# A change to a kernel

A Trainium2 kernel in raw Bass. Each change is traced through the code before it is run; then its result is given, and at the end why.

## The inputs

From the reference program:

~~~python
D_MODEL = 1024
BATCH = 1
SEQ = 512
DEPTH = 1
DEC_BATCH = 8
DEC_SEQ = 1
PAST_LEN = 4096
PAGE_SIZE = 128
N_META = 16
POOL_WIDTH = D_MODEL // 2
POOL_WINDOWS = (2, 4, 8, 16)
N_POOL_GROUPS = len(POOL_WINDOWS)
POOL_GROUP = POOL_WIDTH // N_POOL_GROUPS
POOL_STATE = max(POOL_WINDOWS) - 1
HEAD_DIM = 64
N_HEADS = (D_MODEL // 2) // HEAD_DIM
N_KV_HEADS = 2
GQA_GROUP = N_HEADS // N_KV_HEADS
ATTN_WIDTH = N_HEADS * HEAD_DIM
KV_WIDTH = N_KV_HEADS * HEAD_DIM
MIX_WIDTH = POOL_WIDTH + ATTN_WIDTH
IN_WIDTH = POOL_WIDTH + ATTN_WIDTH + 2 * KV_WIDTH
WINDOW = 128
BLOCK = 128
ROPE_DIM = HEAD_DIM // 4
ROPE_THETA = 500000.0
D_FF = ((8 * D_MODEL // 3 + 127) // 128) * 128
EPS = 1e-6
SCALE = HEAD_DIM ** -0.5
NEG_INF = -1e30
kernel_name = 'hymba_pool_swa_sink_macaron_step'
_drawn_inputs = setup_inputs
def setup_inputs(seed: int = 0) -> dict:
    key = jax.random.key(seed)
    ks = jax.random.split(key, 24)
    nrm = lambda k, shape, scale: scale * jax.random.normal(k, shape, jnp.float32)
    gain = lambda k, shape: 1.0 + 0.05 * jax.random.normal(k, shape, jnp.float32)
    n_win = min(WINDOW, PAST_LEN)
    return {
        'x_prompt': nrm(ks[0], (BATCH, SEQ, D_MODEL), 1.0),
        'x_sample': nrm(ks[1], (DEC_BATCH, DEC_SEQ, D_MODEL), 1.0),
        'state_pool': nrm(ks[2], (DEPTH, DEC_BATCH, POOL_STATE, POOL_WIDTH), 1.0),
        'cache_k': nrm(ks[3], (DEPTH, DEC_BATCH, n_win, N_KV_HEADS, HEAD_DIM), 1.0),
        'cache_v': nrm(ks[4], (DEPTH, DEC_BATCH, n_win, N_KV_HEADS, HEAD_DIM), 1.0),
        'meta_tokens': nrm(ks[5], (N_META, D_MODEL), 1.0),
        'ffn1_norm': gain(ks[6], (DEPTH, D_MODEL)),
        'ffn1_w_gate': nrm(ks[7], (DEPTH, D_MODEL, D_FF), D_MODEL ** -0.5),
        'ffn1_w_up': nrm(ks[8], (DEPTH, D_MODEL, D_FF), D_MODEL ** -0.5),
        'ffn1_w_down': nrm(ks[9], (DEPTH, D_FF, D_MODEL), D_FF ** -0.5),
        'mix_norm': gain(ks[10], (DEPTH, D_MODEL)),
        'w_in': nrm(ks[11], (DEPTH, D_MODEL, IN_WIDTH), D_MODEL ** -0.5),
        'q_norm': gain(ks[12], (DEPTH, HEAD_DIM)),
        'k_norm': gain(ks[13], (DEPTH, HEAD_DIM)),
        'attn_sinks': nrm(ks[14], (DEPTH, N_HEADS), 1.0),
        'pool_w': nrm(ks[15], (DEPTH, N_POOL_GROUPS, POOL_GROUP, POOL_GROUP), POOL_GROUP ** -0.5),
        'pool_scale': gain(ks[16], (DEPTH, POOL_WIDTH)),
        'w_out': nrm(ks[17], (DEPTH, MIX_WIDTH, D_MODEL), MIX_WIDTH ** -0.5),
        'ffn2_norm': gain(ks[18], (DEPTH, D_MODEL)),
        'ffn2_w_gate': nrm(ks[19], (DEPTH, D_MODEL, D_FF), D_MODEL ** -0.5),
        'ffn2_w_up': nrm(ks[20], (DEPTH, D_MODEL, D_FF), D_MODEL ** -0.5),
        'ffn2_w_down': nrm(ks[21], (DEPTH, D_FF, D_MODEL), D_FF ** -0.5),
    }
def setup_inputs(seed=0):
    import zlib
    import numpy as np
    out = dict(_drawn_inputs(seed))
    spreads = {}
    factors = {'q_norm': 8.0, 'attn_sinks': 8.0, 'ffn2_norm': 3.401}
    for name, (base, spread) in spreads.items():
        noise = np.random.default_rng([zlib.crc32(name.encode()), seed]).standard_normal(out[name].shape)
        drawn = base * np.exp(spread * noise) if base else spread * noise
        out[name] = __import__('jax').numpy.asarray(drawn.astype(out[name].dtype))
    for name, factor in factors.items():
        out[name] = (out[name] * factor).astype(out[name].dtype)
    return out
~~~

## The kernel

This version passes the check below. Parts that the changes do not touch are left out, as marked.

~~~python
import math
from contextlib import ExitStack
import numpy as np
import concourse.bass as bass
from concourse import mybir
ALU = mybir.AluOpType
ACT = mybir.ActivationFunctionType
F32 = mybir.dt.float32
F32R = mybir.dt.float32r
BF16 = mybir.dt.bfloat16
AX = mybir.AxisListType.X
P = 128
D = 1024
KD = D // P
F = 2816
KF = F // P
META, SEQ, NDEC = 16, 512, 8
TP = META + SEQ
NT = TP + NDEC
NH_ALL = NT // 2
NOUT = SEQ + NDEC
NH_OUT = NOUT // 2
HD = 64
HEADS, KVH = 8, 2
GQ = HEADS // KVH
WIN = 128
POOLW = 512
NG = 4
WINDOWS = (2, 4, 8, 16)
STATE = 15
BLKS = 6
PAD = (-META) % P
NBLK = (PAD + TP) // P
QT = SEQ // P
PAST = 4096
ROPE = HD // 4
EPS = 1e-6
SCALE = HD ** -0.5
NEG = -1e30
N_CONST = 9
G_POOL, G_Q, G_K = 3 * KD, 3 * KD + NG, 3 * KD + NG + 1
N_GAIN = G_K + 1
RAW = 4
DOWN_T = KF // 2
A_UNITS, B_UNITS, IN_UNITS, OUT_UNITS = 2 * KF, 2 * KD, 10, KD
U_A1 = 0
U_B1 = U_A1 + A_UNITS
U_IN = U_B1 + B_UNITS
U_OUT = U_IN + IN_UNITS
U_A2 = U_OUT + OUT_UNITS
U_B2 = U_A2 + A_UNITS
U_END = U_B2 + B_UNITS
OUT_LOADS = 3
MIX = ["k", "v", "q0", "q1", "q2", "q3", "u0", "u1", "u2", "u3"]
PAIR_USES = ["k", "v", "q0", "q1", "q2", "q3", "u0", "ck", "st", "u1", "P0", "ss", "u2", "P1",
             "sr", "u3", "P2", "sp", "P3", "so"]
PAIR1 = {"v", "q1", "q3", "ck", "st"}
NORMS = ["ffn1", "mix", "k", "q", "ffn2"]
def raw_counts():
    count, total = [], [0] * RAW
    for u in range(U_END):
        q = U_IN <= u < U_OUT and MIX[u - U_IN][0] == "q"
        total[u % RAW] += OUT_LOADS if U_OUT <= u < U_A2 else KVH if q else 1
        count.append(total[u % RAW])
    return count
def tiles_of(u):
    down = U_B1 <= u < U_IN or U_B2 <= u < U_END
    return DOWN_T if down else KD
def build(nc, a):
# ... lines 70 to 73 left out
    ARENA = (nc.sbuf_usable_end - base) // 32 * 32 - 32
    ctx.enter_context(nc.sbuf_tensor("arena", [P, ARENA // 4], F32))
    def place(name, shape, dt=F32, offset=None):
        size = int(np.prod(shape[1:])) * (2 if dt == BF16 else 4)
        size = (size + 31) // 32 * 32
        o = at[0] if offset is None else offset
        if offset is None:
            at[0] += size
            assert at[0] <= ARENA, (name, at[0])
        return nc.alloc_sbuf_tensor_at(name, list(shape), dt, offset=base + o), o + size
    xT, _ = place("xT", [P, KD, NT])
    xhi_at = at[0]
    xhi, _ = place("xhi", [P, KD, NT], F32R)
    xlo, _ = place("xlo", [P, KD, NT], F32R)
    h_at = at[0]
    hhi, _ = place("hhi", [P, KF, NT], F32R)
    hlo, _ = place("hlo", [P, KF, NT], F32R)
    h_end = at[0]
    raw, _ = place("raw", [P, RAW, DOWN_T, P])
    whi, _ = place("whi", [P, 2, DOWN_T, P], F32R)
    wlo, _ = place("wlo", [P, 2, DOWN_T, P], F32R)
    rstd, _ = place("rstd", [P, NT])
    gate, _ = place("gate", [P, NT])
    act_gate, _ = place("act_gate", [P, NT])
    hid, _ = place("hid", [P, NT])
    sq, _ = place("sq", [P, NT])
    sqsum, _ = place("sqsum", [P, NT])
    ident, _ = place("ident", [P, P])
    ones, _ = place("ones", [P, 1])
    headsel, _ = place("headsel", [P, 2])
    nrm, _ = place("nrm", [P, 2, 2 * BLKS])
    qnrm, _ = place("qnrm", [P, 2, GQ * QT * KVH])
    dnrm, _ = place("dnrm", [HD, 2])
    eps64, _ = place("eps64", [P, 1])
    swap, _ = place("swap", [P, P])
    identb, _ = place("identb", [P, P], BF16)
    maskb, _ = place("maskb", [P, 2, 2 * P], BF16)
    eps, _ = place("eps", [P, 1])
    dsum, _ = place("dsum", [P, NDEC])
    small, _ = place("small", [P, 2, 32])
    gains, _ = place("gains", [P, N_GAIN])
    sink, _ = place("sink", [P, HEADS])
    nsink, _ = place("nsink", [P, HEADS])
    ssink, _ = place("ssink", [HD, 2])
# ... lines 118 to 128 left out
    ck, o = place("ck", [P, NDEC, P], offset=o)
    ckT, _ = place("ckT", [P, NDEC, P], offset=ck_at)
# ... lines 131 to 138 left out
    mhi, o = place("mhi", [P, KD, NOUT], F32R, offset=o)
    mlo, o = place("mlo", [P, KD, NOUT], F32R, offset=o)
    utok, o = place("utok", [32, POOLW], offset=o)
    up, o = place("up", [P, 2, 16 + NT], offset=o)
    wsum, o = place("wsum", [P, 2, 16 + NT], offset=o)
    knrm, _ = place("knrm", [P, BLKS, P], offset=o)
    probT, o = place("probT", [P, 2, GQ * P], offset=o)
    dscoreT, o = place("dscoreT", [P, HD], offset=o)
    dprobT, o = place("dprobT", [P, HD], offset=o)
    dprob, o = place("dprob", [HD, P], offset=o)
    dsmall, o = place("dsmall", [HD, 8], offset=o)
    dzsq, o = place("dzsq", [P, NDEC, GQ], offset=o)
    prob_at = o
    zg, o = place("zg", [P, 2, NT], offset=prob_at)
    zsq, o = place("zsq", [P, 2, NT], offset=o)
    prob, _ = place("prob", [P, 2, GQ, 2 * P], offset=prob_at)
    assert o <= h_end, (o, h_end)
    ytok, o = place("ytok", [P, 2, QT, P], offset=xhi_at)
    ysmp, o = place("ysmp", [NDEC, 2, P], offset=o)
    ybuf, o = place("ybuf", [P, 2, NOUT], offset=o)
    ps = ctx.enter_context(nc.psum_tensor("ps", [P, 8, 512], F32))
    pair = [ps[:, 0:2, :], ps[:, 2:4, :]]
    nsum = ps[:, 4:6, :]
    turn = ps[:, 6:8, :]
    scorebank = [ps[:, 2:4, :], ps[:, 4:6, :]]
    def sem(name):
        return ctx.enter_context(nc.semaphore(name))
# ... lines 166 to 172 left out
    evacuated = sem("evacuated")
# ... lines 174 to 206 left out
    pair_filled = sem("pair_filled")
    summed = sem("summed")
    pooled = sem("pooled")
    phi_ready = sem("phi_ready")
    step = sem("step")
    newk_placed = sem("newk_placed")
    scored = sem("scored")
    nmax_ready = sem("nmax_ready")
    exp_ready = sem("exp_ready")
    prob_ready = sem("prob_ready")
    probs_turned = sem("probs_turned")
    probT_a = sem("probT_a")
    probT_b = sem("probT_b")
    attended = sem("attended")
    ohi_ready = sem("ohi_ready")
    olo_ready = sem("olo_ready")
    dnmax_ready = sem("dnmax_ready")
    dexp_ready = sem("dexp_ready")
    dprob_ready = sem("dprob_ready")
    dohi_ready = sem("dohi_ready")
    y_turned = sem("y_turned")
    y_copied = sem("y_copied")
    y_sent = [sem("y_sent0"), sem("y_sent1")]
    mix_sent = sem("mix_sent")
    E_A1 = 5
    E_B1 = E_A1 + 2 * KF
    E_MIX = E_B1 + KD
    E_OUT = E_MIX + len(PAIR_USES)
# ... lines 235 to 238 left out
    E_USE = {u: E_MIX + i for i, u in enumerate(PAIR_USES)}
    before = {}
    for i, u in enumerate(PAIR_USES):
        prev = [v for v in PAIR_USES[:i] if pair_of[v] == pair_of[u]]
        before[u] = E_USE[prev[-1]] + 1 if prev else E_MIX - 1 + pair_of[u]
    filled = {u: i + 1 for i, u in enumerate(extra)}
    summed_at = {0: 1, 1: 3, 2: 6, 3: 10}
    def up_to(const, slope=0, it=None):
        return const if it is None else const + it * slope
    STAGES = [dict(ua=U_A1, ub=U_B1, ea=E_A1, eb=E_B1, c0=0, n=NH_ALL, f0=0, x0=0, w=(0, 1)),
              dict(ua=U_A2, ub=U_B2, ea=E_A2, eb=E_B2, c0=META, n=NH_OUT, f0=KF, x0=2 * KD, w=(2, 3))]
    def blocks(c0, n):
        return [(h, o) for h in range(2) for o in (0, P, n - P)]
    def halves(tile2d, n):
        return tile2d.rearrange("p (s n) -> p s n", n=n)
# ... lines 254 to 370 left out
    def _(pe):
        def product(c, it, slope, dst, tiles, hi, lo, k0, kall, c0, n, wait_k=None, ks=None):
            if ks is None or ks[0] == 0:
                pe.wait_ge(wlo_ready, up_to(c + 1, slope, it))
            for kk in ks or range(tiles):
                k = k0 + kk
                if wait_k:
                    wait_k(k)
                for w, x in ((whi, hi), (whi, lo), (wlo, hi)):
                    for s in range(2):
                        last = nc.tensor.matmul(
                            dst[:, s, 0:n], w[:, c % 2, kk, :], x[:, k, c0 + s * n:c0 + (s + 1) * n],
                            start=(k == 0 and w is whi and x is hi), stop=(k == kall - 1 and w is wlo))
            if not ks or ks[-1] == tiles - 1:
                last.then_inc(unit_done, 1)
# ... lines 386 to 425 left out
            def x_there(k):
                pe.wait_ge(xlo_ready, s["x0"] + k + 1)
# ... lines 428 to 470 left out
        def project(m, ks=None, wait_k=None):
            name = MIX[m]
            if ks is None or ks[0] == 0:
                pe.wait_ge(evacuated, before[name])
            q = name[0] == "q"
            product(U_IN + m, None, 0, pair[pair_of[name]], KD, xhi, xlo, 0, KD,
                    META if q else 0, NH_OUT if q else NH_ALL, wait_k, ks)
        def rotated(x):
            c0, n = (0, NH_ALL) if x == 0 else (META, NH_OUT)
            pe.wait_ge(zg_ready, x + 1)
            if x >= 1:
                pe.wait_ge(sin_ready, x)
            for s in range(2):
                last = nc.tensor.matmul(turn[:, s, 0:n], swap[:, :], zg[:, x % 2, c0 + s * n:c0 + (s + 1) * n],
                                        start=True, stop=True)
            last.then_inc(rot_filled, 1)
# ... lines 487 to 500 left out
        def q_sums(j):
            if j == 0:
                pe.wait_ge(tok_ready, 2)
            pe.wait_ge(zg_ready, j + 2)
            for t in range(QT):
                c = (j * QT + t) * KVH
                nc.tensor.matmul(nsum[:, 0, c:c + KVH], zsq[:, (j + 1) % 2, META + t * P:META + (t + 1) * P],
                                 headsel[:, :], start=True, stop=True)
            if j == GQ - 1:
                for g in range(KVH):
                    rows = slice(g * HD, (g + 1) * HD)
                    last = nc.tensor.matmul(nsum[g * NDEC * GQ:(g + 1) * NDEC * GQ, 1, 0:1], dzsq[rows, :, :],
                                            headsel[rows, g:g + 1], start=True, stop=True)
                last.then_inc(nsum_filled, 1)
        def x_there(k):
            pe.wait_ge(xlo_ready, KD + k + 1)
        half = [[0, 1, 2, 3], [4, 5, 6, 7]]
# ... lines 518 to 553 left out
        def turn_cache():
            dst = use("ck").rearrange("p s n -> p (s n)")
            pe.wait_ge(mixin_loaded, 16 * 6)
            for b in range(NDEC):
                last = nc.tensor.transpose(dst[:, b * P:b * P + WIN - 1], ck[0:WIN - 1, b, :],
                                           ident[0:WIN - 1, 0:WIN - 1])
            last.then_inc(pair_filled, 1)
        def turn_state():
            dst = use("st")
            rows = NDEC * STATE
            for g in range(NG):
                last = nc.tensor.transpose(dst[:, 0, g * rows:(g + 1) * rows], state[0:rows, g * P:(g + 1) * P],
                                           ident[0:rows, 0:rows])
            last.then_inc(pair_filled, 1)
        def pool_map(g):
            dst = use(f"P{g}")
            pe.wait_ge(pooled, g + 1)
            for s in range(2):
                nc.tensor.matmul(dst[:, s, 0:NH_OUT], poolw[:, g, :], gate[:, s * NH_OUT:(s + 1) * NH_OUT],
                                 start=True, stop=True)
            last0 = 16 + TP - STATE
            nc.tensor.transpose(dst[0:STATE + NDEC, 0, 384:512], up[:, g % 2, last0:16 + NT], ident[:, :]
                                ).then_inc(pair_filled, 1)
        def scores(i):
            t, g = divmod(i, 2)
            rows = slice(g * HD, (g + 1) * HD)
            if i < 2:
                pe.wait_ge(masks_made, 1)
                pe.wait_ge(rot_ready, 5)
                pe.wait_ge(root_ready, 4)
                pe.wait_ge(evacuated, E_USE["st"] + 1)
            else:
                pe.wait_ge(olo_ready, i - 1)
            for j in range(GQ):
                dst = scorebank[i % 2][:, j // 2, (j % 2) * 2 * P:(j % 2 + 1) * 2 * P]
                nc.tensor.matmul(dst, identb[:, :], maskb[:, min(t, 1), :], start=(j % 2 == 0), stop=False,
                                 skip_group_check=True)
                last = nc.tensor.matmul(dst, qT[rows, j, t * P:(t + 1) * P], kT[rows, t * P:(t + 2) * P],
                                        start=False, stop=True, skip_group_check=True)
            last.then_inc(scored, 1)
        def turn_probs(i):
            pe.wait_ge(prob_ready, i + 1)
            if i == 0:
                pe.wait_ge(sin_ready, 5)
            else:
                pe.wait_ge(probT_a, i)
                pe.wait_ge(probT_b, i)
            for b in range(2):
                for j in range(GQ):
                    last = nc.tensor.transpose(turn[:, b, j * P:(j + 1) * P], prob[:, i % 2, j, b * P:(b + 1) * P],
                                               ident[:, :])
            last.then_inc(probs_turned, 1)
        def attend(i):
            t, g = divmod(i, 2)
            rows = slice(g * HD, (g + 1) * HD)
            pe.wait_ge(probT_a, i + 1)
            pe.wait_ge(probT_b, i + 1)
            for b in range(2):
                last = nc.tensor.matmul(scorebank[i % 2][rows, 0, :],
                                        tok[:, (t + b) * P + g * HD:(t + b) * P + (g + 1) * HD],
                                        probT[:, b, :], start=(b == 0), stop=(b == 1))
            last.then_inc(attended, 1)
        def decode_scores():
            dst = use("ss")
            pe.wait_ge(newk_placed, 1)
            for g in range(KVH):
                rows = slice(g * HD, (g + 1) * HD)
                for b in range(NDEC):
                    last = nc.tensor.matmul(dst[:, g, b * GQ:(b + 1) * GQ], ckT[rows, b, :],
                                            qT[rows, :, SEQ + b], start=True, stop=True)
            last.then_inc(pair_filled, 1)
        def decode_turn():
            dst = use("sr")
            pe.wait_ge(evacuated, E_USE["ss"] + 1)
            nc.tensor.transpose(dst[0:HD, 0, 0:P], dscoreT[:, :], ident[:, :]).then_inc(pair_filled, 1)
        def decode_turn_back():
            dst = use("sp")
            pe.wait_ge(dprob_ready, 1)
            nc.tensor.transpose(dst[:, 0, 0:HD], dprob[:, :], ident[0:HD, 0:HD]).then_inc(pair_filled, 1)
        def decode_attend():
            dst = use("so")
            pe.wait_ge(evacuated, E_USE["sp"] + 1)
            pe.wait_ge(newv_placed, 16 * NDEC)
            for g in range(KVH):
                rows = slice(g * HD, (g + 1) * HD)
                for b in range(NDEC):
                    c = (g * NDEC + b) * GQ
                    last = nc.tensor.matmul(dst[rows, g, b * GQ:(b + 1) * GQ], cv[:, b, rows],
                                            dprobT[:, c:c + GQ], start=True, stop=True)
            last.then_inc(pair_filled, 1)
        turn_cache()
        q_sums(3)
        rotated(4)
        turn_state()
        project(7)
        scores(0)
        pool_map(0)
        decode_scores()
        scores(1)
        project(8, half[0])
        turn_probs(0)
        project(8, half[1])
        attend(0)
        turn_probs(1)
        scores(2)
        pool_map(1)
        decode_turn()
        project(9, half[0])
        attend(1)
        turn_probs(2)
        scores(3)
        project(9, half[1])
        attend(2)
        turn_probs(3)
        scores(4)
        pool_map(2)
        decode_turn_back()
        for i in range(3, 2 * QT):
            attend(i)
            if i + 1 < 2 * QT:
                turn_probs(i + 1)
            if i + 2 < 2 * QT:
                scores(i + 2)
            if i == 4:
                pool_map(3)
            if i == 5:
                decode_attend()
        for d in range(KD):
            if d == 0:
                pe.wait_ge(evacuated, E_OUT)
            elif d == 1:
                pe.wait_ge(olo_ready, 2 * QT)
            else:
                pe.wait_ge(evacuated, E_OUT + d - 1)
            def mixed_there(k):
                if d == 0 and k == NG:
                    pe.wait_ge(olo_ready, 2 * QT)
            product(U_OUT + d, None, 0, pair[d % 2], KD, mhi, mlo, 0, KD, 0, NH_OUT, mixed_there)
        ffn_products(STAGES[1], True)
    @block.scalar
    def _(act):
# ... lines 695 to 698 left out
        def split_hi(c, it=None, slope=4):
            t = tiles_of(c)
            act.wait_ge(raw_loaded[c % RAW], up_to(16 * rawc[c], 16, it))
            if c >= 2:
                act.wait_ge(unit_done, up_to(c - 1, slope, it))
            nc.scalar.copy(whi[:, c % 2, 0:t, :], raw[:, c % RAW, 0:t, :]).then_inc(whi_ready, 1)
# ... lines 705 to 784 left out
        def split_next(m):
            split_hi(U_IN + m + 2)
        def spread_z(x):
            c0, n = (0, NH_ALL) if x == 0 else (META, NH_OUT)
            act.wait_ge(evacuated, E_USE[MIX[x + (x > 0)]] + 1)
            if x >= 2:
                act.wait_ge(rot_filled, x - 1)
                act.wait_ge(cos_ready, x - 1)
            nc.scalar.activation(zg[:, x % 2, c0:c0 + 2 * n], gate[:, c0:c0 + 2 * n], ACT.Copy,
                                 scale=gains[:, G_Q + (x == 0):G_Q + (x == 0) + 1])
            sq_x = nc.scalar.activation(zsq[:, x % 2, c0:c0 + 2 * n], gate[:, c0:c0 + 2 * n], ACT.Square)
            if x:
                sq_x = nc.scalar.activation(dzsq[:, :, x - 1], gate[:, TP:NT], ACT.Square)
            sq_x.then_inc(zg_ready, 1)
        def exps(i):
            act.wait_ge(nmax_ready, i + 1)
            if i >= 2:
                act.wait_ge(probs_turned, i - 1)
            s = i % 2
            for j in range(GQ):
                nc.scalar.activation(prob[:, s, j, :], scorebank[s][:, j // 2, (j % 2) * 2 * P:(j % 2 + 1) * 2 * P],
                                     ACT.Exp, scale=qscale(i, j), bias=small[:, s, 4 + j:5 + j],
                                     accum_out=small[:, s, 12 + j:13 + j])
            nc.scalar.activation(small[:, s, 16:20], small[:, s, 8:12], ACT.Exp).then_inc(exp_ready, 1)
        def out_probT(i):
            act.wait_ge(probs_turned, i + 1)
            if i >= 1:
                act.wait_ge(attended, i)
            nc.scalar.copy(probT[:, 0, :], turn[:, 0, :]).then_inc(probT_a, 1)
        def out_hi(i):
            t, g = divmod(i, 2)
            rows = slice(g * HD, (g + 1) * HD)
            act.wait_ge(attended, i + 1)
            nc.scalar.copy(mhi[rows, NG:NG + GQ, t * P:(t + 1) * P],
                           scorebank[i % 2][rows, 0, :].rearrange("p (j q) -> p j q", j=GQ)).then_inc(ohi_ready, 1)
        def pool_hi(g):
            act.wait_ge(pair_filled, filled[f"P{g}"])
            nc.scalar.activation(halves(mhi[:, g, :], NH_OUT), pair[0][:, :, 0:NH_OUT], ACT.Copy,
                                 scale=gains[:, G_POOL + g:G_POOL + g + 1]).then_inc(phi_ready, 1)
        split_next(0)
        spread_z(0)
        split_next(1)
# ... lines 827 to 838 left out
        nc.scalar.activation(dnrm[:, 0:1], nsum[0:HD, 1, 0:1], ACT.Sqrt, scale=1.0, bias=eps64[0:HD, 0:1]
                             ).then_inc(root_ready, 1)
        split_next(7)
        pool_hi(0)
        exps(0)
        exps(1)
        out_probT(0)
        split_next(8)
        out_hi(0)
        out_probT(1)
        pool_hi(1)
        exps(2)
        act.wait_ge(dnmax_ready, 1)
        nc.scalar.activation(dprob[:, :], pair[0][0:HD, 0, 0:P], ACT.Exp, scale=dnrm[:, 1:2], bias=dsmall[:, 1:2],
                             accum_out=dsmall[:, 3:4])
        nc.scalar.activation(dsmall[:, 4:5], dsmall[:, 2:3], ACT.Exp).then_inc(dexp_ready, 1)
        out_hi(1)
        out_probT(2)
        exps(3)
        split_next(9)
        out_hi(2)
        out_probT(3)
        pool_hi(2)
        exps(4)
        for i in range(3, 2 * QT):
            out_hi(i)
            if i + 1 < 2 * QT:
                out_probT(i + 1)
            if i + 2 < 2 * QT:
                exps(i + 2)
            if i == 4:
                pool_hi(3)
            if i == 5:
                act.wait_ge(pair_filled, filled["so"])
                for g in range(KVH):
                    rows = slice(g * HD, (g + 1) * HD)
                    last = nc.scalar.copy(mhi[rows, NG:NG + GQ, SEQ:NOUT],
                                          pair[0][rows, g, 0:NDEC * GQ].rearrange("p (b j) -> p j b", b=NDEC))
                last.then_inc(dohi_ready, 1)
        for d in range(KD):
            split_hi(U_OUT + d + 2)
            act.wait_ge(evacuated, E_OUT + d + 1)
            x_hi(d, 2, META, NH_OUT, 2 * KD)
        norm(2, META, NH_OUT)
# ... lines 883 to 887 left out
    def _(dve):
        steps = [0]
        def chain(ins):
            steps[0] += 1
            ins.then_inc(step, 1)
            dve.wait_ge(step, steps[0])
# ... lines 894 to 996 left out
        def split_next(m):
            split_lo(U_IN + m + 2)
# ... lines 999 to 1002 left out
        def take_z(x):
            c0, n = (0, NH_ALL) if x == 0 else (META, NH_OUT)
            dve.wait_ge(zg_ready, x) if x else None
            scaled(x + (x > 0), gate[:, c0:c0 + 2 * n], c0, n)
# ... lines 1007 to 1019 left out
        def pool_mean(g):
            w = WINDOWS[g]
            src = up[:, g % 2, :]
            win = wsum[:, g % 2, :]
            if g:
                dve.wait_ge(pair_filled, filled[f"P{g - 1}"])
            dve.wait_ge(summed, summed_at[g])
            nc.vector.scalar_tensor_tensor(out=gate[:, 0:SEQ], in0=win[:, 16 + META:16 + TP], scalar=1.0 / w,
                                           in1=src[:, 16 + META:16 + TP], op0=ALU.mult, op1=ALU.subtract)
            chain(nc.vector.tensor_copy(stT[:, g, :, STATE], src[:, 16 + TP:16 + NT]))
            chain(nc.vector.tensor_reduce(dsum[:, :], stT[:, g, :, STATE + 1 - w:STATE + 1], AX, ALU.add))
            nc.vector.scalar_tensor_tensor(out=gate[:, SEQ:NOUT], in0=dsum[:, :], scalar=1.0 / w,
                                           in1=src[:, 16 + TP:16 + NT], op0=ALU.mult, op1=ALU.subtract
                                           ).then_inc(pooled, 1)
        def pool_lo(g):
            dve.wait_ge(phi_ready, g + 1)
            nc.vector.scalar_tensor_tensor(out=halves(mlo[:, g, :], NH_OUT), in0=pair[0][:, :, 0:NH_OUT],
                                           scalar=gains[:, G_POOL + g:G_POOL + g + 1], in1=halves(mhi[:, g, :].bitcast(F32), NH_OUT),
                                           op0=ALU.mult, op1=ALU.subtract)
            nc.vector.tensor_copy(utok[0:STATE + NDEC, g * P:(g + 1) * P], pair[0][0:STATE + NDEC, 0, 384:512]
                                  ).then_inc(evacuated, 1)
        def take_u(g):
            if g >= 2:
                dve.wait_ge(pair_filled, filled[f"P{g - 2}"])
                dve.wait_ge(summed, summed_at[g - 2])
            scaled(6 + g, up[:, g % 2, 16:16 + NT], 0, NH_ALL)
        def maxima(i):
            s = i % 2
            g = i % 2
            dve.wait_ge(scored, i + 1)
            sc = scorebank[s].rearrange("p s (j k) -> p (s j) k", k=2 * P)
            chain(nc.vector.tensor_reduce(small[:, s, 0:4], sc, AX, ALU.max))
            chain(nc.vector.tensor_tensor(small[:, s, 28:32], small[:, s, 0:4], qscale(i), ALU.mult))
            chain(nc.vector.scalar_tensor_tensor(out=small[:, s, 4:8], in0=small[:, s, 28:32], scalar=-1.0,
                                                 in1=nsink[:, g * GQ:(g + 1) * GQ], op0=ALU.mult, op1=ALU.min))
            nc.vector.tensor_tensor(small[:, s, 8:12], small[:, s, 4:8], sink[:, g * GQ:(g + 1) * GQ], ALU.add
                                    ).then_inc(nmax_ready, 1)
        def normalise(i):
            s = i % 2
            dve.wait_ge(exp_ready, i + 1)
            chain(nc.vector.tensor_tensor(small[:, s, 20:24], small[:, s, 12:16], small[:, s, 16:20], ALU.add))
            chain(nc.vector.reciprocal(small[:, s, 24:28], small[:, s, 20:24]))
            for j in range(GQ):
                last = nc.vector.tensor_scalar(prob[:, s, j, :], prob[:, s, j, :], small[:, s, 24 + j:25 + j], None,
                                               ALU.mult)
            last.then_inc(prob_ready, 1)
        def out_probT(i):
            dve.wait_ge(probs_turned, i + 1)
            if i >= 1:
                dve.wait_ge(attended, i)
            nc.vector.tensor_copy(probT[:, 1, :], turn[:, 1, :]).then_inc(probT_b, 1)
        def out_lo(i):
            t, g = divmod(i, 2)
            rows = slice(g * HD, (g + 1) * HD)
            dve.wait_ge(ohi_ready, i + 1)
            nc.vector.tensor_tensor(mlo[rows, NG:NG + GQ, t * P:(t + 1) * P],
                                    scorebank[i % 2][rows, 0, :].rearrange("p (j q) -> p j q", j=GQ),
                                    mhi[rows, NG:NG + GQ, t * P:(t + 1) * P].bitcast(F32), ALU.subtract
                                    ).then_inc(olo_ready, 1)
        take_z(0)
        split_next(0)
# ... lines 1081 to 1106 left out
        split_next(6)
        dve.wait_ge(pair_filled, filled["ck"])
        nc.vector.tensor_copy(ckT[:, :, 0:WIN - 1],
                              pair[1].rearrange("p s n -> p (s n)").rearrange("p (b k) -> p b k", b=NDEC)[
# ... lines 1111 to 1114 left out
        nc.vector.reciprocal(qnrm[:, 1, :], qnrm[:, 0, :])
        nc.vector.reciprocal(dnrm[:, 1:2], dnrm[:, 0:1]).then_inc(inv_ready, 1)
        dve.wait_ge(inv_ready, 4)
        dve.wait_ge(pair_filled, filled["st"])
        nc.vector.tensor_copy(stT[:, :, :, 0:STATE],
                              pair[1][:, 0, 0:NG * NDEC * STATE].rearrange("p (g b t) -> p g b t", g=NG, b=NDEC)
                              ).then_inc(evacuated, 1)
        dve.wait_ge(evacuated, E_USE["st"] + 1)
        pool_mean(0)
        take_u(1)
        split_next(7)
        maxima(0)
        pool_lo(0)
        dve.wait_ge(pair_filled, filled["ss"])
        nc.vector.tensor_copy(dscoreT[:, :].rearrange("p (g c) -> p g c", g=KVH), pair[0][:, :, 0:NDEC * GQ]
                              ).then_inc(evacuated, 1)
        normalise(0)
        maxima(1)
        pool_mean(1)
        normalise(1)
        out_probT(0)
        take_u(2)
        split_next(8)
        out_lo(0)
        out_probT(1)
        maxima(2)
        pool_lo(1)
        dve.wait_ge(pair_filled, filled["sr"])
        chain(nc.vector.tensor_reduce(dsmall[:, 0:1], pair[0][0:HD, 0, 0:P], AX, ALU.max))
        chain(nc.vector.tensor_tensor(dsmall[:, 7:8], dsmall[:, 0:1], dnrm[:, 1:2], ALU.mult))
        chain(nc.vector.scalar_tensor_tensor(out=dsmall[:, 1:2], in0=dsmall[:, 7:8], scalar=-1.0,
                                             in1=ssink[:, 1:2], op0=ALU.mult, op1=ALU.min))
        nc.vector.tensor_tensor(dsmall[:, 2:3], dsmall[:, 1:2], ssink[:, 0:1], ALU.add).then_inc(dnmax_ready, 1)
        normalise(2)
        pool_mean(2)
        dve.wait_ge(dexp_ready, 1)
        nc.vector.tensor_tensor(dsmall[:, 5:6], dsmall[:, 3:4], dsmall[:, 4:5], ALU.add).then_inc(evacuated, 1)
        dve.wait_ge(evacuated, E_USE["sr"] + 1)
        chain(nc.vector.reciprocal(dsmall[:, 6:7], dsmall[:, 5:6]))
        nc.vector.tensor_scalar(dprob[:, :], dprob[:, :], dsmall[:, 6:7], None, ALU.mult).then_inc(dprob_ready, 1)
        out_lo(1)
        out_probT(2)
        maxima(3)
        take_u(3)
        split_next(9)
        normalise(3)
        out_lo(2)
        out_probT(3)
        maxima(4)
        pool_lo(2)
        dve.wait_ge(pair_filled, filled["sp"])
        nc.vector.tensor_copy(dprobT[:, :], pair[0][:, 0, 0:HD]).then_inc(evacuated, 1)
        normalise(4)
        for i in range(3, 2 * QT):
            out_lo(i)
            if i + 1 < 2 * QT:
                out_probT(i + 1)
            if i + 2 < 2 * QT:
                maxima(i + 2)
            if i == 3:
                pool_mean(3)
            if i + 2 < 2 * QT:
                normalise(i + 2)
            if i == 4:
                pool_lo(3)
            if i == 5:
                dve.wait_ge(dohi_ready, 1)
                for g in range(KVH):
                    rows = slice(g * HD, (g + 1) * HD)
                    last = nc.vector.tensor_tensor(
                        mlo[rows, NG:NG + GQ, SEQ:NOUT],
                        pair[0][rows, g, 0:NDEC * GQ].rearrange("p (b j) -> p j b", b=NDEC),
                        mhi[rows, NG:NG + GQ, SEQ:NOUT].bitcast(F32), ALU.subtract)
                last.then_inc(evacuated, 1)
        for d in range(KD):
            dve.wait_ge(unit_done, U_OUT + d + 1)
            x_d = halves(xT[:, d, META:NT], NH_OUT)
            nc.vector.tensor_tensor(x_d, pair[d % 2][:, :, 0:NH_OUT], x_d, ALU.add).then_inc(evacuated, 1)
            split_lo(U_OUT + d + 2)
            x_lo(d, 2, META, NH_OUT, 2 * KD)
# ... lines 1195 to 1199 left out
    def _(pool):
        def square(d, e0, c0, n, done, it=None):
            pool.wait_ge(evacuated, up_to(e0 + d + 1, 1, it))
            x_d = tile(xT, d, it, c0, 2 * n, 1)
            nc.gpsimd.tensor_tensor(sq[:, c0:c0 + 2 * n], x_d, x_d, ALU.mult).then_inc(sq_ready, 1)
            pool.wait_ge(sq_ready, up_to(done + d + 1, 1, it))
            nc.gpsimd.tensor_tensor(sqsum[:, c0:c0 + 2 * n], sqsum[:, c0:c0 + 2 * n], sq[:, c0:c0 + 2 * n],
                                    ALU.add).then_inc(sqsum_ready, 1)
            pool.wait_ge(sqsum_ready, up_to(done + d + 1, 1, it))
# ... lines 1209 to 1226 left out
        for x in range(5):
            cols = slice(0 if x == 0 else META, NT)
            pool.wait_ge(zg_ready, x + 1)
            if x == 1:
                pool.wait_ge(qk_ready, 1)
            nc.gpsimd.tensor_tensor(hid[:, cols], zg[:, x % 2, cols], cosT[:, cols], ALU.mult
                                    ).then_inc(cos_ready, 1)
            pool.wait_ge(cos_ready, x + 1)
            pool.wait_ge(sin_ready, x + 1)
            dst = hid[:, :] if x == 0 else qT[:, x - 1, :]
            nc.gpsimd.tensor_tensor(dst, hid[:, cols], sq[:, cols], ALU.add).then_inc(rot_ready, 1)
            pool.wait_ge(rot_ready, x + 1)
        pool.wait_ge(pads_zero, 4)
        done = 0
        for g in range(NG):
            pool.wait_ge(evacuated, E_USE[f"u{g}"] + 1)
            if g:
                pool.wait_ge(pooled, g)
            src = up[:, g % 2, :]
            for s in range(g + 1):
                dst = wsum[:, (2 * g - s) % 2, :]
                nc.gpsimd.tensor_tensor(dst[:, 16:16 + TP], src[:, 16:16 + TP],
                                        src[:, 16 - (1 << s):16 + TP - (1 << s)], ALU.add).then_inc(summed, 1)
                done += 1
                pool.wait_ge(summed, done)
                src = dst
        pool.wait_ge(sqsum_zero, 2)
        with pool.Fori(0, KD) as it:
            square(0, E_OUT, META, NH_OUT, KD, it)
    ctx.close()
# ... lines 1257 to 1259 left out
    half = ROPE // 2
# ... lines 1261 to 1275 left out
def kernel(**inputs):
# ... lines 1277 to 1298 left out
    a = {n: nc.dram_tensor(n, v.shape, f32, kind="ExternalInput").ap() for n, v in given.items()}
    a |= {n: nc.dram_tensor(n, v, f32, kind="ExternalOutput").ap() for n, v in outs.items()}
# ... lines 1301 to 1307 left out
~~~

## The check

Each version is built for the chip and then run in the instruction-level simulator with its race detector on. The run must end, and the outputs must be finite and agree with the reference within bounds. A version can fail by a data race, a semaphore race, a deadlock, NaN or inf, wrong values, a read of memory that it has not written, or a refusal by the build. The simulator fills memory that was never written with NaN and refuses most reads of bytes that still belong to an earlier tile.

## Change 1, to the kernel above

~~~diff
--- before.py
+++ after.py
@@ -52,8 +52,8 @@
 U_END = U_B2 + B_UNITS
 OUT_LOADS = 3
 MIX = ["k", "v", "q0", "q1", "q2", "q3", "u0", "u1", "u2", "u3"]
-PAIR_USES = ["k", "v", "q0", "q1", "q2", "q3", "u0", "ck", "st", "u1", "P0", "ss", "u2", "P1",
-             "sr", "u3", "P2", "sp", "P3", "so"]
+PAIR_USES = ["k", "v", "q0", "q1", "q2", "q3", "u0", "ck", "u1", "st", "ss", "sr", "P0", "u2", "P1",
+             "u3", "sp", "P2", "so", "P3"]
 PAIR1 = {"v", "q1", "q3", "ck", "st"}
 NORMS = ["ffn1", "mix", "k", "q", "ffn2"]
 def raw_counts():
@@ -142,10 +142,12 @@
     up, o = place("up", [P, 2, 16 + NT], offset=o)
     wsum, o = place("wsum", [P, 2, 16 + NT], offset=o)
     knrm, _ = place("knrm", [P, BLKS, P], offset=o)
+    dscore, _ = place("dscore", [HD, P], offset=o)
     probT, o = place("probT", [P, 2, GQ * P], offset=o)
-    dscoreT, o = place("dscoreT", [P, HD], offset=o)
+    dscoreT, _ = place("dscoreT", [P, HD], offset=o)
     dprobT, o = place("dprobT", [P, HD], offset=o)
     dprob, o = place("dprob", [HD, P], offset=o)
+    dout, o = place("dout", [P, NDEC, GQ], offset=o)
     dsmall, o = place("dsmall", [HD, 8], offset=o)
     dzsq, o = place("dzsq", [P, NDEC, GQ], offset=o)
     prob_at = o
@@ -156,6 +158,7 @@
     ytok, o = place("ytok", [P, 2, QT, P], offset=xhi_at)
     ysmp, o = place("ysmp", [NDEC, 2, P], offset=o)
     ybuf, o = place("ybuf", [P, 2, NOUT], offset=o)
+    pooled_out = act_gate[:, 0:NOUT]
     ps = ctx.enter_context(nc.psum_tensor("ps", [P, 8, 512], F32))
     pair = [ps[:, 0:2, :], ps[:, 2:4, :]]
     nsum = ps[:, 4:6, :]
@@ -208,6 +211,7 @@
     summed = sem("summed")
     pooled = sem("pooled")
     phi_ready = sem("phi_ready")
+    plo_ready = sem("plo_ready")
     step = sem("step")
     newk_placed = sem("newk_placed")
     scored = sem("scored")
@@ -224,6 +228,7 @@
     dexp_ready = sem("dexp_ready")
     dprob_ready = sem("dprob_ready")
     dohi_ready = sem("dohi_ready")
+    dolo_ready = sem("dolo_ready")
     y_turned = sem("y_turned")
     y_copied = sem("y_copied")
     y_sent = [sem("y_sent0"), sem("y_sent1")]
@@ -583,7 +588,7 @@
                 pe.wait_ge(root_ready, 4)
                 pe.wait_ge(evacuated, E_USE["st"] + 1)
             else:
-                pe.wait_ge(olo_ready, i - 1)
+                pe.wait_ge(exp_ready, i - 1)
             for j in range(GQ):
                 dst = scorebank[i % 2][:, j // 2, (j % 2) * 2 * P:(j % 2 + 1) * 2 * P]
                 nc.tensor.matmul(dst, identb[:, :], maskb[:, min(t, 1), :], start=(j % 2 == 0), stop=False,
@@ -596,8 +601,7 @@
             if i == 0:
                 pe.wait_ge(sin_ready, 5)
             else:
-                pe.wait_ge(probT_a, i)
-                pe.wait_ge(probT_b, i)
+                pe.wait_ge(olo_ready, i)
             for b in range(2):
                 for j in range(GQ):
                     last = nc.tensor.transpose(turn[:, b, j * P:(j + 1) * P], prob[:, i % 2, j, b * P:(b + 1) * P],
@@ -609,7 +613,7 @@
             pe.wait_ge(probT_a, i + 1)
             pe.wait_ge(probT_b, i + 1)
             for b in range(2):
-                last = nc.tensor.matmul(scorebank[i % 2][rows, 0, :],
+                last = nc.tensor.matmul(turn[rows, 0, :],
                                         tok[:, (t + b) * P + g * HD:(t + b) * P + (g + 1) * HD],
                                         probT[:, b, :], start=(b == 0), stop=(b == 1))
             last.then_inc(attended, 1)
@@ -642,53 +646,52 @@
                                             dprobT[:, c:c + GQ], start=True, stop=True)
             last.then_inc(pair_filled, 1)
         turn_cache()
+        project(7, half[0])
         q_sums(3)
         rotated(4)
+        project(7, half[1])
         turn_state()
-        project(7)
         scores(0)
-        pool_map(0)
         decode_scores()
         scores(1)
-        project(8, half[0])
-        turn_probs(0)
-        project(8, half[1])
-        attend(0)
-        turn_probs(1)
-        scores(2)
-        pool_map(1)
         decode_turn()
-        project(9, half[0])
-        attend(1)
-        turn_probs(2)
-        scores(3)
-        project(9, half[1])
-        attend(2)
-        turn_probs(3)
-        scores(4)
-        pool_map(2)
-        decode_turn_back()
-        for i in range(3, 2 * QT):
-            attend(i)
-            if i + 1 < 2 * QT:
-                turn_probs(i + 1)
+        pool_map(0)
+        project(8)
+        def out_product(d, ks):
+            def mixed_there(k):
+                if k == 0:
+                    pe.wait_ge(plo_ready, NG)
+                if k == NG and d == 0:
+                    pe.wait_ge(dolo_ready, 1)
+                    pe.wait_ge(olo_ready, 2 * QT)
+            if d == 0 and ks[0] == 0:
+                pe.wait_ge(evacuated, E_OUT)
+            elif d >= 2:
+                pe.wait_ge(evacuated, E_OUT + d - 1)
+            product(U_OUT + d, None, 0, pair[d % 2], KD, mhi, mlo, 0, KD, 0, NH_OUT, mixed_there, ks)
+        for i in range(2 * QT):
+            turn_probs(i)
             if i + 2 < 2 * QT:
                 scores(i + 2)
-            if i == 4:
+            attend(i)
+            if i == 0:
+                pool_map(1)
+            elif i == 1:
+                project(9, half[0])
+            elif i == 2:
+                project(9, half[1])
+            elif i == 3:
+                decode_turn_back()
+                pool_map(2)
+            elif i == 4:
+                decode_attend()
+            elif i == 5:
                 pool_map(3)
-            if i == 5:
-                decode_attend()
-        for d in range(KD):
-            if d == 0:
-                pe.wait_ge(evacuated, E_OUT)
-            elif d == 1:
-                pe.wait_ge(olo_ready, 2 * QT)
-            else:
-                pe.wait_ge(evacuated, E_OUT + d - 1)
-            def mixed_there(k):
-                if d == 0 and k == NG:
-                    pe.wait_ge(olo_ready, 2 * QT)
-            product(U_OUT + d, None, 0, pair[d % 2], KD, mhi, mlo, 0, KD, 0, NH_OUT, mixed_there)
+            elif i == 6:
+                out_product(0, [0, 1, 2, 3])
+        out_product(0, [4, 5, 6, 7])
+        for d in range(1, KD):
+            out_product(d, list(range(KD)))
         ffn_products(STAGES[1], True)
     @block.scalar
     def _(act):
@@ -816,11 +819,10 @@
             rows = slice(g * HD, (g + 1) * HD)
             act.wait_ge(attended, i + 1)
             nc.scalar.copy(mhi[rows, NG:NG + GQ, t * P:(t + 1) * P],
-                           scorebank[i % 2][rows, 0, :].rearrange("p (j q) -> p j q", j=GQ)).then_inc(ohi_ready, 1)
+                           turn[rows, 0, :].rearrange("p (j q) -> p j q", j=GQ)).then_inc(ohi_ready, 1)
         def pool_hi(g):
-            act.wait_ge(pair_filled, filled[f"P{g}"])
-            nc.scalar.activation(halves(mhi[:, g, :], NH_OUT), pair[0][:, :, 0:NH_OUT], ACT.Copy,
-                                 scale=gains[:, G_POOL + g:G_POOL + g + 1]).then_inc(phi_ready, 1)
+            act.wait_ge(evacuated, E_USE[f"P{g}"] + 1)
+            nc.scalar.copy(mhi[:, g, :], pooled_out[:, :]).then_inc(phi_ready, 1)
         split_next(0)
         spread_z(0)
         split_next(1)
@@ -839,42 +841,31 @@
         nc.scalar.activation(dnrm[:, 0:1], nsum[0:HD, 1, 0:1], ACT.Sqrt, scale=1.0, bias=eps64[0:HD, 0:1]
                              ).then_inc(root_ready, 1)
         split_next(7)
-        pool_hi(0)
         exps(0)
         exps(1)
-        out_probT(0)
-        split_next(8)
-        out_hi(0)
-        out_probT(1)
-        pool_hi(1)
-        exps(2)
         act.wait_ge(dnmax_ready, 1)
-        nc.scalar.activation(dprob[:, :], pair[0][0:HD, 0, 0:P], ACT.Exp, scale=dnrm[:, 1:2], bias=dsmall[:, 1:2],
+        nc.scalar.activation(dprob[:, :], dscore[:, :], ACT.Exp, scale=dnrm[:, 1:2], bias=dsmall[:, 1:2],
                              accum_out=dsmall[:, 3:4])
         nc.scalar.activation(dsmall[:, 4:5], dsmall[:, 2:3], ACT.Exp).then_inc(dexp_ready, 1)
-        out_hi(1)
-        out_probT(2)
-        exps(3)
-        split_next(9)
-        out_hi(2)
-        out_probT(3)
-        pool_hi(2)
-        exps(4)
-        for i in range(3, 2 * QT):
+        pool_hi(0)
+        split_next(8)
+        for i in range(2 * QT):
+            out_probT(i)
             out_hi(i)
-            if i + 1 < 2 * QT:
-                out_probT(i + 1)
             if i + 2 < 2 * QT:
                 exps(i + 2)
-            if i == 4:
+            if i == 0:
+                pool_hi(1)
+            elif i == 2:
+                split_next(9)
+            elif i == 3:
+                pool_hi(2)
+            elif i == 4:
+                act.wait_ge(evacuated, E_USE["so"] + 1)
+                nc.scalar.copy(mhi[:, NG:NG + GQ, SEQ:NOUT], dout[:, :, :].rearrange("p b j -> p j b")
+                               ).then_inc(dohi_ready, 1)
+            elif i == 5:
                 pool_hi(3)
-            if i == 5:
-                act.wait_ge(pair_filled, filled["so"])
-                for g in range(KVH):
-                    rows = slice(g * HD, (g + 1) * HD)
-                    last = nc.scalar.copy(mhi[rows, NG:NG + GQ, SEQ:NOUT],
-                                          pair[0][rows, g, 0:NDEC * GQ].rearrange("p (b j) -> p j b", b=NDEC))
-                last.then_inc(dohi_ready, 1)
         for d in range(KD):
             split_hi(U_OUT + d + 2)
             act.wait_ge(evacuated, E_OUT + d + 1)
@@ -1031,11 +1022,12 @@
             nc.vector.scalar_tensor_tensor(out=gate[:, SEQ:NOUT], in0=dsum[:, :], scalar=1.0 / w,
                                            in1=src[:, 16 + TP:16 + NT], op0=ALU.mult, op1=ALU.subtract
                                            ).then_inc(pooled, 1)
-        def pool_lo(g):
-            dve.wait_ge(phi_ready, g + 1)
-            nc.vector.scalar_tensor_tensor(out=halves(mlo[:, g, :], NH_OUT), in0=pair[0][:, :, 0:NH_OUT],
-                                           scalar=gains[:, G_POOL + g:G_POOL + g + 1], in1=halves(mhi[:, g, :].bitcast(F32), NH_OUT),
-                                           op0=ALU.mult, op1=ALU.subtract)
+        def pool_out(g):
+            dve.wait_ge(pair_filled, filled[f"P{g}"])
+            if g:
+                dve.wait_ge(plo_ready, g)
+            nc.vector.tensor_scalar(halves(pooled_out[:, :], NH_OUT), pair[0][:, :, 0:NH_OUT],
+                                    gains[:, G_POOL + g:G_POOL + g + 1], None, ALU.mult)
             nc.vector.tensor_copy(utok[0:STATE + NDEC, g * P:(g + 1) * P], pair[0][0:STATE + NDEC, 0, 384:512]
                                   ).then_inc(evacuated, 1)
         def take_u(g):
@@ -1073,7 +1065,7 @@
             rows = slice(g * HD, (g + 1) * HD)
             dve.wait_ge(ohi_ready, i + 1)
             nc.vector.tensor_tensor(mlo[rows, NG:NG + GQ, t * P:(t + 1) * P],
-                                    scorebank[i % 2][rows, 0, :].rearrange("p (j q) -> p j q", j=GQ),
+                                    turn[rows, 0, :].rearrange("p (j q) -> p j q", j=GQ),
                                     mhi[rows, NG:NG + GQ, t * P:(t + 1) * P].bitcast(F32), ALU.subtract
                                     ).then_inc(olo_ready, 1)
         take_z(0)
@@ -1115,77 +1107,65 @@
         nc.vector.reciprocal(qnrm[:, 1, :], qnrm[:, 0, :])
         nc.vector.reciprocal(dnrm[:, 1:2], dnrm[:, 0:1]).then_inc(inv_ready, 1)
         dve.wait_ge(inv_ready, 4)
+        take_u(1)
+        split_next(7)
         dve.wait_ge(pair_filled, filled["st"])
         nc.vector.tensor_copy(stT[:, :, :, 0:STATE],
                               pair[1][:, 0, 0:NG * NDEC * STATE].rearrange("p (g b t) -> p g b t", g=NG, b=NDEC)
                               ).then_inc(evacuated, 1)
         dve.wait_ge(evacuated, E_USE["st"] + 1)
-        pool_mean(0)
-        take_u(1)
-        split_next(7)
         maxima(0)
-        pool_lo(0)
         dve.wait_ge(pair_filled, filled["ss"])
         nc.vector.tensor_copy(dscoreT[:, :].rearrange("p (g c) -> p g c", g=KVH), pair[0][:, :, 0:NDEC * GQ]
                               ).then_inc(evacuated, 1)
+        pool_mean(0)
+        dve.wait_ge(pair_filled, filled["sr"])
+        nc.vector.tensor_copy(dscore[:, :], pair[0][0:HD, 0, 0:P]).then_inc(evacuated, 1)
+        dve.wait_ge(evacuated, E_USE["sr"] + 1)
+        pool_out(0)
+        maxima(1)
         normalise(0)
-        maxima(1)
-        pool_mean(1)
-        normalise(1)
-        out_probT(0)
-        take_u(2)
-        split_next(8)
-        out_lo(0)
-        out_probT(1)
-        maxima(2)
-        pool_lo(1)
-        dve.wait_ge(pair_filled, filled["sr"])
-        chain(nc.vector.tensor_reduce(dsmall[:, 0:1], pair[0][0:HD, 0, 0:P], AX, ALU.max))
+        chain(nc.vector.tensor_reduce(dsmall[:, 0:1], dscore[:, :], AX, ALU.max))
         chain(nc.vector.tensor_tensor(dsmall[:, 7:8], dsmall[:, 0:1], dnrm[:, 1:2], ALU.mult))
         chain(nc.vector.scalar_tensor_tensor(out=dsmall[:, 1:2], in0=dsmall[:, 7:8], scalar=-1.0,
                                              in1=ssink[:, 1:2], op0=ALU.mult, op1=ALU.min))
         nc.vector.tensor_tensor(dsmall[:, 2:3], dsmall[:, 1:2], ssink[:, 0:1], ALU.add).then_inc(dnmax_ready, 1)
-        normalise(2)
-        pool_mean(2)
+        pool_mean(1)
+        normalise(1)
         dve.wait_ge(dexp_ready, 1)
-        nc.vector.tensor_tensor(dsmall[:, 5:6], dsmall[:, 3:4], dsmall[:, 4:5], ALU.add).then_inc(evacuated, 1)
-        dve.wait_ge(evacuated, E_USE["sr"] + 1)
+        chain(nc.vector.tensor_tensor(dsmall[:, 5:6], dsmall[:, 3:4], dsmall[:, 4:5], ALU.add))
         chain(nc.vector.reciprocal(dsmall[:, 6:7], dsmall[:, 5:6]))
         nc.vector.tensor_scalar(dprob[:, :], dprob[:, :], dsmall[:, 6:7], None, ALU.mult).then_inc(dprob_ready, 1)
-        out_lo(1)
-        out_probT(2)
-        maxima(3)
-        take_u(3)
-        split_next(9)
-        normalise(3)
-        out_lo(2)
-        out_probT(3)
-        maxima(4)
-        pool_lo(2)
-        dve.wait_ge(pair_filled, filled["sp"])
-        nc.vector.tensor_copy(dprobT[:, :], pair[0][:, 0, 0:HD]).then_inc(evacuated, 1)
-        normalise(4)
-        for i in range(3, 2 * QT):
-            out_lo(i)
-            if i + 1 < 2 * QT:
-                out_probT(i + 1)
+        take_u(2)
+        split_next(8)
+        for i in range(2 * QT):
+            out_probT(i)
             if i + 2 < 2 * QT:
                 maxima(i + 2)
-            if i == 3:
+            out_lo(i)
+            if i == 0:
+                pool_out(1)
+            elif i == 2:
+                pool_mean(2)
+            elif i == 3:
+                dve.wait_ge(pair_filled, filled["sp"])
+                nc.vector.tensor_copy(dprobT[:, :], pair[0][:, 0, 0:HD]).then_inc(evacuated, 1)
+                pool_out(2)
+            elif i == 4:
                 pool_mean(3)
+                dve.wait_ge(pair_filled, filled["so"])
+                for g in range(KVH):
+                    rows = slice(g * HD, (g + 1) * HD)
+                    last = nc.vector.tensor_copy(dout[rows, :, :],
+                                                 pair[0][rows, g, 0:NDEC * GQ].rearrange("p (b j) -> p b j", b=NDEC))
+                last.then_inc(evacuated, 1)
+            elif i == 5:
+                pool_out(3)
             if i + 2 < 2 * QT:
                 normalise(i + 2)
-            if i == 4:
-                pool_lo(3)
-            if i == 5:
-                dve.wait_ge(dohi_ready, 1)
-                for g in range(KVH):
-                    rows = slice(g * HD, (g + 1) * HD)
-                    last = nc.vector.tensor_tensor(
-                        mlo[rows, NG:NG + GQ, SEQ:NOUT],
-                        pair[0][rows, g, 0:NDEC * GQ].rearrange("p (b j) -> p j b", b=NDEC),
-                        mhi[rows, NG:NG + GQ, SEQ:NOUT].bitcast(F32), ALU.subtract)
-                last.then_inc(evacuated, 1)
+            if i == 2:
+                take_u(3)
+                split_next(9)
         for d in range(KD):
             dve.wait_ge(unit_done, U_OUT + d + 1)
             x_d = halves(xT[:, d, META:NT], NH_OUT)
@@ -1237,8 +1217,7 @@
             nc.gpsimd.tensor_tensor(dst, hid[:, cols], sq[:, cols], ALU.add).then_inc(rot_ready, 1)
             pool.wait_ge(rot_ready, x + 1)
         pool.wait_ge(pads_zero, 4)
-        done = 0
-        for g in range(NG):
+        def window_sums(g):
             pool.wait_ge(evacuated, E_USE[f"u{g}"] + 1)
             if g:
                 pool.wait_ge(pooled, g)
@@ -1247,9 +1226,23 @@
                 dst = wsum[:, (2 * g - s) % 2, :]
                 nc.gpsimd.tensor_tensor(dst[:, 16:16 + TP], src[:, 16:16 + TP],
                                         src[:, 16 - (1 << s):16 + TP - (1 << s)], ALU.add).then_inc(summed, 1)
-                done += 1
-                pool.wait_ge(summed, done)
+                pool.wait_ge(summed, summed_at[g] - g + s)
                 src = dst
+        def pool_lo(g):
+            pool.wait_ge(phi_ready, g + 1)
+            nc.gpsimd.tensor_tensor(mlo[:, g, :], pooled_out[:, :], mhi[:, g, :].bitcast(F32), ALU.subtract
+                                    ).then_inc(plo_ready, 1)
+        window_sums(0)
+        window_sums(1)
+        pool_lo(0)
+        window_sums(2)
+        pool_lo(1)
+        window_sums(3)
+        pool_lo(2)
+        pool.wait_ge(dohi_ready, 1)
+        nc.gpsimd.tensor_tensor(mlo[:, NG:NG + GQ, SEQ:NOUT], dout[:, :, :].rearrange("p b j -> p j b"),
+                                mhi[:, NG:NG + GQ, SEQ:NOUT].bitcast(F32), ALU.subtract).then_inc(dolo_ready, 1)
+        pool_lo(3)
         pool.wait_ge(sqsum_zero, 2)
         with pool.Fori(0, KD) as it:
             square(0, E_OUT, META, NH_OUT, KD, it)
~~~

### Trace

1. Hunks in order.
 - `PAIR_USES`: u1 moves before st; ss, sr, P0 follow; so moves before P3.
 - SBUF: `dscore` shares probT's offset, `dscoreT` shares dprobT's, `dout` is new, and `pooled_out` is `act_gate[:, 0:NOUT]`.
 - Semaphores: `plo_ready`, `dolo_ready`.
 - PE: scores waits exp_ready, turn_probs waits olo_ready, attend writes `turn` bank 6; the order of work changes, and `out_product` splits d=0.
 - ACT: out_hi reads `turn`, pool_hi reads `pooled_out`, the decode exp reads `dscore`, one regular loop.
 - DVE: `pool_out` replaces pool_lo, copies to dscore and dout, reordered.
 - Pool: `window_sums` as a function, plus `pool_lo` and the decode low part.

2. Does DVE raise `evacuated` in the new list's order? After ck come take_u(1), st, ss, sr and pool_out(0). Then come take_u(2)=u2, P1 at i=0, u3 at the end of i=2, sp and P2 at i=3, so at i=4, P3 at i=5. The list reads ck, u1, st, ss, sr, P0, u2, P1, u3, sp, P2, so, P3. They match, and E_OUT is P3's count. The increment inside `scaled` is unseen.

3. PE's fills: ck, st, ss, sr, P0, P1, sp, P2, so, P3. That is the list without MIX names. The definition of `extra` is left out; if it follows list order, `filled` agrees.

4. Pair 0's reuse chain is u0, u1, ss, sr, P0, u2, P1, u3, sp, P2, so, P3, each waiting for the previous one's evacuation. Between `project(7, half[0])` and half[1] only banks 4-5 (q_sums) and 6-7 (rotated) are written. Project 9's halves enclose turn_probs(2), scores(4), attend(2), in banks 6-7, 2-3, 6. No start flag touches the open group in banks 0-1.

5. Can scores(i+2) overwrite a bank still read? It waits `exp_ready >= i+1`, raised after exps(i). ScalarE is strict FIFO, so the four reads precede the increment. DVE's maxima(i) preceded `nmax_ready`, which exps(i) waited for. For i=2 the wait is 1, for i=7 it is 6. out_hi no longer reads scorebank, so the dropped olo wait is not needed there.

6. `turn` bank 6: turn_probs(i) writes both banks, ACT and DVE copy them out, and attend(i) waits probT_a and probT_b at i+1 before overwriting. out_hi(i) waits attended, out_lo(i) waits ohi_ready, turn_probs(i+1) waits `olo_ready, i+1`. So no two engines meet in a bank. The dropped probT waits are already passed by attend(i) on PE. At i=0, sin_ready 5 covers the rotation's readers.

7. Slots of prob and small. exps(2) waits probs_turned 1 before writing prob slot 0. maxima(2) follows normalise(0) and normalise(1) on DVE and waits scored 3, which needs exp_ready 1, so small slot 0 is no longer read by exps(0). At i=5, maxima(7) follows normalise(5), which ran at i=3. This is ordered.

8. dscore bytes are the first 512 of probT block 0, and also lie under knrm. DVE fills them after sr is filled; DVE's reduction precedes dnmax_ready. ACT's exp reads them after that wait, and ACT's own out_probT(0) overwrites them later in FIFO order. DVE's out_probT starts at byte 2048. knrm's readers are in the left-out setup; keys must be done before scores(0), and sr follows scores(1) on PE. A reader outside that path is not shown, but probT already covered those bytes.

9. dscoreT is read by decode_turn; dprobT is written only after sp is filled, later on PE. dout is 128 bytes and dscoreT frees 256, so the total shrinks. dout's [64,8,4] copies each keep to their own partitions; both banks hold the so product. P3 waits for so's evacuation.

10. pooled_out: pool_out(g) writes all 520 columns through halves of 260, and the later utok copy raises evacuated. pool_hi(g) waits for that count. Pool's pool_lo waits phi_ready g+1; the next pool_out waits plo_ready g. The chain DVE, ACT, Pool, DVE is closed. Other use of act_gate in this phase is not printed; its name and the FFN stages suggest none.

11. Pool operands are all SBUF: pooled_out, dout, mhi as F32, with mlo as F32R output. The legal rule it must keep, no PSUM on GpSimd, holds. ACT's single dohi copy and Pool's subtraction both iterate 128x4x8. mlo values equal the former product minus mhi, with the gain already applied once.

12. Pool counters: `summed_at[g] - g + s` gives 1; 2,3; 4,5,6; 7..10, the actual increments. Slots are 0; 0,1; 0,1,0; 0,1,0,1, and pool_mean(g) reads g%2. Each overwrite waits pooled g.

13. Moved take_u(1): up[1] has no earlier window reader. take_u(2) waits P0 filled and summed 1; take_u(3) waits P1 filled and summed 3. pool_mean(1), (2), (3) wait P0, P1, P2 before rewriting gate.

14. Deadlock, opening: project(7) needs unit U_IN+7's split, issued as split_next(5), before split_next(6) on DVE. DVE's take_u(1) follows inv_ready, which needs q_sums(3); PE issues that between halves and waits only zg_ready. Then st, scores(0), ss, scores(1), sr, P0 match DVE's st, maxima(0), ss, mean 0, sr, pool_out(0), maxima(1). P0 needs pooled 1, given before sr.

15. Deadlock, before and in the loop: ACT's split_next(8) needs project(8), which needs P0 evacuated, already past on DVE. ACT then reaches out_probT(0). DVE take_u(2) needs only project(8). At i=0 DVE's pool_out(1) needs P1 (u2 evacuated, pooled 2) and plo_ready 1 (phi 1 on ACT), both prior. At i=2 take_u(3) needs project(9) half[1], after attend(2), whose probT copies come first; ACT's split_next(9) needs the same.

16. At i=3 pool_out(2) needs plo_ready 2; Pool reaches it through sums 2 and phi 2. At i=4 pool_mean(3) needs summed 10, from u3 and pooled 3; then so needs P2 evacuated. At i=5 pool_out(3) needs plo_ready 3, from phi 3. ACT's i=4 wait for so precedes no one DVE needs there. dohi then frees pool_lo(3).

17. out_product(0) at i=6 waits E_OUT, wlo (split before the loop) and plo_ready 4. That needs phi 4 and dohi, given at i=5 and 4. Then turn_probs(7) proceeds. The second half waits dolo and olo 8; start stays at k=0 and unit_done is raised once at k=7. d=1 enters pair 1: olo 8 follows ohi 8, which follows exps(6) on ACT, so bank 2-3 is free.

18. No fault found. The riskiest new access is attend's write into `turn` bank 6, closed by the probT waits and by `pe.wait_ge(olo_ready, i)`; next is the reuse of act_gate, closed by plo_ready for its printed uses. Hidden uses of act_gate and hidden evacuation targets keep some doubt. The forecast is a pass.

Verdict before the run: it passes the check (chance of passing: 79 in 100).

### Result

The version failed with a data race.

~~~text
RaceCondition: Single-core race (core 0)
WRITE(probT_105) without proper synchronization with prior op READ(dscore_104) which is Activation instruction #170, but this WRITE is only synchronized with Activation instructions through #164.
Prior Instruction I-3358 : ACT Activation wait:S[dnmax_ready]>=1 out=[dt.float32@dprob_108_set:[[128, 64], [1, 128]], dt.float32@dsmall_110_set+3:[[8, 64], [1, 1]]] in=[dt.float32@dscore_104_set:[[128, 64], [1, 128]], dt.float32@dsmall_110_set+1:[[8, 64], [1, 1]], dt.float32@dnrm_68_set+1:[[2, 64], [1, 1]], 0] func=ActivationFunctionType.Exp 
Current Instruction I-3366 : ACT TensorCopy wait:S[probs_turned]>=1 out=[dt.float32@probT_105_set:[[1024, 128], [1, 512]]] in=[dt.float32@ps_set+3072:[[4096, 128], [1, 512]]]  update:S[probT_a]++1
  Fi
~~~

## Trying a fix

The prior op is ACT's decode exp, instruction #170, which reads `dscore`; the racing write is ACT's `out_probT(0)`. `dscore` shares probT's offset, so its 512 bytes lie in block 0. The write waits `probs_turned` at 1, which goes back over `turn_probs(0)`, `prob_ready` and `normalise(0)` to `exps(0)`. With five activations per call, #164 closes `exps(0)`, 165 to 169 are `exps(1)`, and 170 comes after. Step 8 took FIFO order for completion. The new `dscore` placement set it off. A repair needs a completion wait on ACT between the read and the loop. `dexp_ready` is raised by the activation behind #170, so ACT can wait for it there, and the overlay stays. DVE's dprobT write over dscoreT is covered by the sr and sp waits. The message is cut at its end.

~~~diff
--- before.py
+++ after.py
@@ -850,4 +850,5 @@
         pool_hi(0)
         split_next(8)
+        act.wait_ge(dexp_ready, 1)
         for i in range(2 * QT):
             out_probT(i)
~~~

The wait puts the decode exp's completion before every write of probT by ACT. Its only increment comes from an activation already issued, which depends on `dnmax_ready` and nothing later, so no cycle arises; no bytes or counts change. DVE's probT half starts at byte 2048, clear of `dscore`. The remaining risk is a second fault later in the loop or in left-out lines, such as act_gate's other uses or the order of `extra`. The printed waits there recount cleanly. Chance of passing: 84 in 100.

The patched version passed the check.

The run confirms that no race is left in the simulator; the patched version was not run on a chip. The patch cures the fault: the added wait makes the decode Exp's completion precede `out_probT(0)`, and nothing of the change is given up. "A repair needs a completion wait on ACT between the read and the loop" is too narrow: inside `out_probT(0)`, ahead of its copy, would also do, and so would a wait for `dexp_ready` on PE ahead of `turn_probs(0)`, since the copy waits for the `probs_turned` that it raises. The forecast's risks about act_gate's other uses and `extra` were guesses at left-out lines.

## Why change 1 failed

The deciding rule comes from the message: a place on ACT's queue does not order two of its instructions like these for this check; the later write needs a wait or an explicit drain that covers the earlier read. Before the change the Exp read `pair[0][0:HD, 0, 0:P]`, in PSUM, so this pair did not exist. Harm on a chip is unclear: the Trainium skill's PSUM page calls ScalarE's queue strict FIFO, and three instructions lie between.

The trace in hindsight. Step 8 found the very overlap and closed it wrongly: "ACT's own out_probT(0) overwrites them later in FIFO order." It did not trace what the write's own wait, `probs_turned >= 1`, proves complete. The code shows the checker's demand: DVE's `chain` raises `step` and waits on it after its own instructions, and Pool waits on `summed` and `cos_ready`, which it raised itself.

Step 8's other half holds: DVE's reduction is covered by `dnmax_ready`. Step 18 ranked attend's write into `turn` and the reuse of `act_gate` as the risks; the patched version keeps both and passes, and the shared `dscore` bytes went unnamed there.

To carry over: when a change lays a new buffer over another's bytes, trace the later writer's semaphore wait back to the instruction it proves complete, even if reader and writer share an engine; between two compute instructions on ACT, DVE or Pool, queue order alone does not satisfy this check.
